# A change to a kernel

A Trainium2 kernel in raw Bass. Each change is traced through the code before it is run; then its result is given, and at the end why.

## The inputs

From the reference program:

~~~python
D_MODEL = 1024
BATCH = 1
SEQ = 512
DEPTH = 1
RET_HEADS = 4
RET_DK = 256
RET_DV = 512
RET_CHUNK = 128
RET_QK_W = RET_HEADS * RET_DK
RET_V_W = RET_HEADS * RET_DV
ATT_GROUPS = ((128, 1), (512, 4), (2048, 16))
N_ATT_GROUPS = len(ATT_GROUPS)
ATT_HEADS_PER_GROUP = 4
ATT_HEAD_DIM = 128
ATT_GROUP_W = ATT_HEADS_PER_GROUP * ATT_HEAD_DIM
N_ATT_HEADS = N_ATT_GROUPS * ATT_HEADS_PER_GROUP
REL_BUCKETS = 32
REL_MAX_DIST = 2048
D_FF = 4 * D_MODEL
N_BRANCHES = 2
RMS_EPS = 1e-6
GN_EPS = 1e-5
ROPE_BASE = 10000.0
IN_SIZES = ([RET_QK_W, RET_QK_W, RET_V_W, RET_V_W]
            + [ATT_GROUP_W] * (3 * N_ATT_GROUPS)
            + [D_MODEL] * N_BRANCHES)
IN_COLS = sum(IN_SIZES)
IN_OFFSETS = [sum(IN_SIZES[:i + 1]) for i in range(len(IN_SIZES) - 1)]
DEPTH_2 = 2
GRID_W = 64
CTX_LEN = 256
N_GROUPS = 4
GROUP_W = D_MODEL // N_GROUPS
HEAD_DIM = 64
N_HEADS = GROUP_W // HEAD_DIM
NA_WIN_ROWS = 8
NA_WIN_COLS = 16
SGU_CHUNK = 128
DIFF_QK_DIM = HEAD_DIM // 2
def setup_inputs(seed=0):
    out = dict(first_inputs(seed))
    for name, value in second_inputs(seed + 1).items():
        if name != "x":
            out[name + "_2"] = value
    return out
def setup_inputs(seed=0):
    import zlib
    import numpy as np
    out = dict(_drawn_inputs(seed))
    spreads = {}
    factors = {'norm1_g': 5.035,
     'ret_gn_g': 8.0,
     'ret_gn_b': 8.0,
     'norm2_g': 3.656,
     'norm1_g_2': 8.0,
     'norm2_g_2': 4.787,
     'na_rpb_2': 38.24,
     'sgu_ln_g_2': 8.0,
     'sgu_ln_b_2': 8.0,
     'sgu_b_2': 8.0,
     'diff_lq1_2': 8.0,
     'diff_lk1_2': 8.0,
     'diff_lq2_2': 8.0,
     'diff_lk2_2': 8.0,
     'diff_subln_g_2': 64.0,
     'final_g_2': 9.058}
    for name, (base, spread) in spreads.items():
        noise = np.random.default_rng([zlib.crc32(name.encode()), seed]).standard_normal(out[name].shape)
        drawn = base * np.exp(spread * noise) if base else spread * noise
        out[name] = __import__('jax').numpy.asarray(drawn.astype(out[name].dtype))
    for name, factor in factors.items():
        out[name] = (out[name] * factor).astype(out[name].dtype)
    return out
~~~

## The kernel

This version passes the check below. Parts that the changes do not touch are left out, as marked.

~~~python
from contextlib import ExitStack
import concourse.bass as bass
from concourse import mybir
F32 = mybir.dt.float32
F32R = mybir.dt.float32r
ALU = mybir.AluOpType
ACT = mybir.ActivationFunctionType
AX = mybir.AxisListType
P = 128
DM = 1024
KT = DM // P
S = 512
SC = 256
FF = 4 * DM
RET_HEADS, RET_DK, RET_DV = 4, 256, 512
# ... lines 16 to 21 left out
NEG = -1e30
# ... lines 23 to 25 left out
GW = 256
HD = 64
NA_ROWS, NA_COLS, GRID = 8, 16, 64
NB_DR, NB_W = 2 * NA_ROWS - 1, 128
NB_ROW = NB_DR * NB_W
DIFF_D = 32
LAM_INIT = (0.2, 0.8 - 0.6 * 0.7408182206817179)
# ... lines 33 to 49 left out
def bc(ap, n):
    return bass.AP(ap.tensor, ap.offset, [ap.ap[0], [0, n], *ap.ap[1:]])
def unit_plan():
# ... lines 53 to 57 left out
        n += count
    first["end"] = n
    results = [2 * i for i in range(n + 1)]
    with_ctx = [2] * n
# ... lines 62 to 68 stand in the diff
        n += 61
        first[f"end_{l}"] = n
# ... lines 71 to 76 stand in the diff
        first[name] = s
        s += sum(slots) * (3 if "body" in name else 1)
    assert first["w_in_0"] == 80 and s == 128, (first, s)
    return first
# ... lines 81 to 85 left out
        self.head, self.tile, self.ctx, self.group, self.pos, self.size = head, tile, of_ctx, group, pos, size
# ... lines 87 to 92 left out
def build(nc, d, out):
# ... lines 94 to 97 left out
    def R(n, sec=0):
        return RESULTS[n] if isinstance(n, int) else n * RATE[sec][0] + RATE[sec][1]
# ... lines 100 to 102 left out
    with ctx:
        def at(name, shape, dtype, offset):
            return nc.alloc_sbuf_tensor_at(name, shape, dtype, offset=offset)
        def sem(name):
            return ctx.enter_context(nc.semaphore(name))
# ... lines 108 to 112 left out
        X = at("X", [P, KT, S], F32, o)
# ... lines 114 to 124 left out
        eps_t = at("eps_t", [P, 3], F32, o + 2432)
# ... lines 126 to 146 left out
        H0 = o
        hs_hi = at("hs_hi", [P, KT, S], F32R, H0)
        hs_lo = at("hs_lo", [P, KT, S], F32R, H0 + 16384)
# ... lines 150 to 184 left out
        bias = at("bias", [P, 4 * S], F32, F1 + 69632)
# ... lines 186 to 191 left out
        F2 = F1 + 16384
# ... lines 193 to 198 left out
        CX = at("CX", [P, KT, SC], F32, CXO)
        c_tok = at("c_tok", [P, 2, DM], F32, F1 + 49152)
        hc_hi = at("hc_hi", [P, KT, SC], F32R, F1)
        hc_lo = at("hc_lo", [P, KT, SC], F32R, F1 + 8192)
        sgu = at("sgu", [P, 6, 512], F32, F2)
        fo = at("fo", [P, 2, S], F32, F2 + 12288)
        foc = at("foc", [P, 2, SC], F32, F2 + 16384)
        y_diff = at("y_diff", [P, 6, GW], F32, F2 + 12288)
# ... lines 207 to 215 stand in the diff
        y_ss = at("y_ss", [P, 6, 4], F32, Q2 + 37888)
        y_std = at("y_std", [P, 6, 4], F32, Q2 + 37984)
        ln_st = at("ln_st", [P, 6, 6], F32, Q2 + 38080)
        ln_mv = at("ln_mv", [P, 6, 2], F32, Q2 + 38240)
        ln_std = at("ln_std", [P, 6], F32, Q2 + 38304)
        ln_rstd = at("ln_rstd", [P, 6], F32, Q2 + 38336)
        den = at("den", [P, 2, 4], F32, Q2 + 38368)
        rden = at("rden", [P, 2, 4], F32, Q2 + 38400)
# ... lines 224 to 244 stand in the diff
        naq_lo = at("naq_lo", [P, 2, S], F32R, H0 + 4096)
# ... lines 246 to 260 stand in the diff
        PS = ctx.enter_context(nc.psum_tensor("psum", [P, 8, 512], F32))
        G = [PS[:, i, :] for i in range(4)]
        X0, X1, C0, C1 = (PS[:, i, :] for i in range(4, 8))
        X01 = PS[:, 4:6, :].rearrange("p b n -> p (b n)")[:, 0:768]
# ... lines 265 to 268 left out
        CB = [C0, C1]
# ... lines 270 to 276 left out
        hi_done, lo_done = sem("w_hi_done"), sem("w_lo_done")
        gemm_done, psum_free = sem("gemm_done"), sem("psum_free")
# ... lines 279 to 292 left out
        csq_ready, csq_used, x_scaled = sem("ctx_squares_ready"), sem("ctx_squares_used"), sem("x_scaled")
# ... lines 294 to 306 left out
        vrow2_in, lam_in, lam_dot, lam_exp = (sem(n_) for n_ in ("vrow2_in", "lam_in", "lam_dot", "lam_exp"))
        rpb_in, nb_out = [sem("rpb_in0"), sem("rpb_in1")], [sem("nb_out0"), sem("nb_out1")]
        ctx_in, ct_done, ct_read = sem("ctx_in"), sem("ct_done"), sem("ct_read")
        cc_in, rope2_in, ws_in, dft_in, ln_in, bb_in = (
            sem(n_) for n_ in ("cc_in", "rope2_in", "ws_in", "dft_in", "ln_in", "bb_in"))
        f1_done, u_evac, rot_done, rot_read, ws_done, wst_ready, f2_done, f2_read = (
            sem(n_) for n_ in ("f1_done", "u_evac", "rot_done", "rot_read", "ws_done", "wst_ready", "f2_done", "f2_read"))
        mv_ready, lnstd_ready, vn_ready, sg_done, sg_out = (
            sem(n_) for n_ in ("ln_stats", "ln_std_ready", "v_normed", "sgu_mm", "sgu_out"))
        (df_s, df_split, df_mx, df_e1, df_e2, df_comb, df_t, df_pt, df_pv, df_out, ss_ready, ystd_ready, yd_ready, df_hi,
         nq_split, nqhi_done, nk_hi, nk_split) = (
            sem(n_) for n_ in ("df_s1", "df_split", "df_max", "df_e1", "df_e2", "df_comb", "df_t", "df_pt", "df_pv", "df_out",
# ... lines 319 to 323 left out
        stacked, stacked_c = [sem("stacked0"), sem("stacked1")], sem("stacked_ctx")
        nb_dram = nc.dram_tensor("nb_scratch", [2, 4, GRID, NB_ROW], F32, kind="Internal").ap()
        wada2 = d["ada_w_2"].rearrange("l (k p) n -> l p k n", p=P)
        win2 = d["w_in_2"].rearrange("l (k p) n -> l p k n", p=P)
# ... lines 328 to 340 left out
        def feed(sp, load, w1, w2, n0, between=None):
# ... lines 342 to 359 left out
        def _(sp):
            def load(n, par, src, kt=KT):
                if not (isinstance(n, int) and n < 2):
                    sp.wait_ge(lo_done, n - 1)
                sp.dma_start(raw[par][:, 0:kt], src).then_inc(w_in[par], 16)
            def cols(w, c, k0=0, kt=KT):
                return w[:, k0:k0 + kt, bass.ds(c, 256)]
# ... lines 367 to 377 left out
            for j, name in enumerate(("diff_lq1_2", "diff_lk1_2", "diff_lq2_2", "diff_lk2_2")):
                sp.dma_start(lrow[:, j], bass.AP(d[name].tensor, 0, [[0, P], [DIFF_D, 2], [1, DIFF_D]])).then_inc(lam_in, 16)
# ... lines 380 to 402 left out
            with sp.Fori(1, RET_HEADS) as h:
                sp.wait_ge(s_masked, 4 * h)
                sp.dma_start(decay[:], d["decay"][bass.ds(h, 1)].rearrange("a p s -> (a p) s")).then_inc(decay_in, 16)
# ... lines 406 to 411 left out
            for p_ in range(2):
                n = FU["att0"] + 9 * p_
                for hh in range(2):
                    c = (2 * p_ + hh) * P
                    for g in range(GROUPS):
                        u = n + 6 * hh + g
                        sp.wait_ge(lo_done, u - 1)
                        for qk in range(2):
                            last = sp.dma_start(raw[u % 2][:, :, qk * P:(qk + 1) * P], wqk[:, :, g, qk, c:c + P])
                            last.then_inc(w_in[u % 2], 8 * 2)
# ... lines 422 to 426 left out
            for j in range(4):
                load(FU["att_out"] + j, j % 2, cols(wao, 256 * j, 0, 4), 4)
            for j in range(4):
                load(FU["w_o"] + j, j % 2, cols(wo, 256 * j))
            def load_context():
                sp.wait_ge(gemm_done, R(FU["ff"]))
                sp.dma_start(c_tok[:], d["ctx_2"].rearrange("b (t p) n -> p (b t) n", p=P)).then_inc(ctx_in, 16)
            feed(sp, load, wf1, wf2, FU["ff"], load_context)
# ... lines 435 to 474 stand in the diff
                for h in range(4):
                    for up in range(2):
                        src = bass.AP(nb_dram.tensor, (l * 4 + h) * GRID * NB_ROW + (1 - up) * NB_W + GRID - 1,
                                      [[NB_ROW - 1, GRID], [NB_W, NB_DR - 1], [1, GRID]])
# ... lines 479 to 490 left out
        def _(pe):
# ... lines 492 to 495 left out
            def gemm(n, par, act_hi, act_lo, kt=KT, tokens=None, ready=None, cact=None, cready=None, sec=0, inside=None, between=None, mid=None, c_first=False,
                     halves=(None, None)):
                pe.wait_ge(lo_done, n + 1)
                def contextual():
                    pe.wait_ge(psum_free, R(n - 2, sec) + (WITH_CTX[n - 2] if isinstance(n, int) else 3))
                    dst = CB[par]
                    for m in range(2):
# ... lines 503 to 513 left out
                        if m == 1:
                            mm.then_inc(gemm_done, 1)
# ... lines 516 to 520 left out
                if by_row_tile:
                    if not (isinstance(n, int) and n < 2):
                        pe.wait_ge(psum_free, R(n - 2, sec) + 2)
                    for k in range(kt):
                        pe.wait_ge(ready[0], ready[1](k))
                        for m in range(2):
                            mm = product(G[2 * par + m][:], w_hi[par][:, k, m * P:(m + 1) * P], w_lo[par][:, k, m * P:(m + 1) * P],
                                         act_hi[:, k, :], act_lo[:, k, :], k == 0, k == kt - 1)
                            if k == kt - 1:
                                mm.then_inc(gemm_done, 1)
# ... lines 531 to 556 left out
            tile_tok = lambda t: slice(P * t, P * t + P)
# ... lines 558 to 846 left out
            for l in range(2):
                wc = l == 0
                T = 6 if wc else 4
# ... lines 850 to 853 left out
                    norm_spread()
                    keep_warm(spare, 4)
                if not wc:
                    keep_warm(spare, 9)
# ... lines 858 to 864 stand in the diff
                         c_first=n + u == C_FIRST, halves=(None, hidden_under_context) if n + u == C_FIRST else (None, None),
                         mid=(lambda: norm_spread(C0, SC)) if not wc and u == 1 else None)
                    if u == 0:
                        if wc:
                            norm_spread()
                        else:
# ... lines 871 to 880 stand in the diff
                    src, tt = (fo, t) if t < 4 else (foc, t - 4)
                    for c in range(2):
# ... lines 883 to 914 stand in the diff
                    for g in range(4):
                        c_ = (t % 2) * GW + g * HD
                        mm = pe.matmul(G[1 + t // 2][:, c_:c_ + HD], wst[:, g, :], sgu[:, t, GW + g * HD:GW + (g + 1) * HD],
# ... lines 918 to 923 stand in the diff
                def df_score(i, it):
                    tok = slice(it.tile * P, (it.tile + 1) * P)
                    if it.pos == 0:
# ... lines 927 to 933 stand in the diff
                        t_ = 2 * it.head + half
                        q_ = (qcs if it.ctx else qs)[:, t_, tok]
                        for a_, b_ in ([(S, S + SC)] if it.ctx else [(0, SC), (SC, S + SC)] if half else [(0, S), (S, S + SC)]):
                            c_ = 768 * half + a_ - (S if it.ctx else 0)
                            mm = pe.matmul(S3[i % 2][:, c_:c_ + b_ - a_], q_, ks[:, t_, a_:b_], start=True, stop=True)
# ... lines 939 to 951 left out
                def na_score(i, it):
# ... lines 953 to 965 left out
                    a_ = 0 if it.ctx else S
                    product(dst[:, a_:a_ + SC], q_hi, q_lo, nakc_hi[rows, c, :], nakc_lo[rows, c, :], True, True).then_inc(na_s, 1)
# ... lines 968 to 1022 left out
        def _(act):
# ... lines 1024 to 1030 left out
            def hi_loop(base, k, i, per, kt=KT, rate=2):
                n0_ = base + k
# ... lines 1033 to 1207 left out
            for p_ in range(2):
# ... lines 1209 to 1218 left out
                for j in range(9):
                    hi(n + j + 1)
                    for m in range(2):
                        b_ = evac(n + j, (n + j) % 2, m)
# ... lines 1223 to 1258 left out
            for j in range(4):
                u = FU["att_out"] + j
                hi(u + 1, 4 if j < 3 else KT)
                for m in range(2):
                    q = 2 * j + m
                    b_ = evac(u, u % 2, m)
# ... lines 1265 to 1278 left out
            def hidden(b, n, p0, nxt, q, sec, nr, mf):
                for j in range(2):
# ... lines 1281 to 1287 left out
                    for r_ in range(nr):
                        act.wait_ge(psum_free, R(n + j, sec) + r_ + 1)
                        if r_ < 2:
                            act.copy(mid_hi[q][:, 2 * j + r_, :], r_t[r_][:]).then_inc(midhi_done, 1)
# ... lines 1292 to 1294 left out
            def feed_forward(n0, end, sec, nr, mf, ahead=None):
# ... lines 1296 to 1315 left out
                def last(j):
# ... lines 1317 to 1322 left out
            def context_tiles():
                for k in range(KT):
                    act.wait_ge(ct_done, k + 1)
                    act.copy(CX[:, k, :], (X0, C0)[k % 2][:, 0:SC]).then_inc(ct_read, 1)
# ... lines 1327 to 1332 left out
            for l in range(2):
                wc = l == 0
                T = 6 if wc else 4
                n = FU[f"w_in_{l}"]
                if not wc:
                    norm(x_tiles(FU["end_0"] - 4), (6, 7))
                    ctx_squares(R(FU["end_0"] - 1) + 3)
                norm_hi(mod2[l][:, 0, 0:8], hj, unit=None if wc else n + 1)
                hj += 1 if wc else 2
                fm = {0: (fo, foc), 1: (naq, naqc), 2: (nak, nakc), 6: (dfq, dfqc), 7: (dfk, dfkc)}
                for u in range(9):
                    if 0 < u < 8:
                        hi(n + u + 1)
# ... lines 1346 to 1382 stand in the diff
                def take_pt(i, it, done_t, pt_ok, pv):
                    act.wait_ge(done_t, i0 + i + 1)
                    if i0 + i:
                        act.wait_ge(pv, i0 + i)
                    nt = it.keys // P
                    act.copy(pt2[:, 0:nt, :], T2[:, 0:it.keys].rearrange("p (t n) -> p t n", t=nt)).then_inc(pt_ok, 1)
                def df_exps(i, it):
# ... lines 1390 to 1394 left out
                    for half, (dst, done) in enumerate(((sba[i % 2], df_e1), (sbb[i % 2], df_e2))):
                        act.activation(dst[:, 0:it.keys], S3[i % 2][:, 768 * half:768 * half + it.keys], ACT.Exp,
                                       bias=dneg[:, i % 2, half:half + 1],
                                       accum_out=dden[:, it.group % 2, half, it.pos:it.pos + 1]).then_inc(done, 1)
                df_exps(0, its[0])
                for i in range(N_):
                    if i + 1 < N_:
                        df_exps(i + 1, its[i + 1])
                    if i == N_ - 4:
                        act.copy(nak_hi[:], nak[:]).then_inc(nk_hi, 1)
                    elif i == N_ - 3:
                        act.copy(naq_hi[:], naq[:]).then_inc(nqhi_done, 1)
                    elif i == N_ - 2:
                        act.copy(nakc_hi[:], nakc[:]).then_inc(nk_hi, 1)
                        if wc:
                            act.copy(naqc_hi[:], naqc[:]).then_inc(nqhi_done, 1)
# ... lines 1411 to 1427 left out
                act.activation(y_std[:, 0:T, :], y_ss[:, 0:T, :], ACT.Sqrt, bias=eps_t[:, 0:1],
                               scale=1.0 / HD).then_inc(ystd_ready, 1)
# ... lines 1430 to 1464 left out
        def _(dve):
# ... lines 1466 to 1636 left out
            def rotate(n, t):
                dve.wait_ge(psum_free, R(n + 1 + t // 2))
                cos, sin = rope[:, 0, :], rope[:, 1, :]
                a, b = qk_raw[:, t, :], qk_raw[:, t + 1, :]
                dve.tensor_tensor(rope_t[0][:], b, sin, ALU.mult)
                dve.tensor_tensor(rope_t[1][:], b, cos, ALU.mult)
                dve.tensor_tensor(qk_rot[:, t, :], a, cos, ALU.mult)
                dve.tensor_tensor(qk_rot[:, t + 1, :], a, sin, ALU.mult)
                dve.drain()
                dve.tensor_tensor(qk_rot[:, t, :], qk_rot[:, t, :], rope_t[0][:], ALU.subtract)
                last = dve.tensor_tensor(qk_rot[:, t + 1, :], qk_rot[:, t + 1, :], rope_t[1][:], ALU.add)
                if t == 2:
                    last.then_inc(roped, 1)
                dve.drain()
# ... lines 1651 to 1770 left out
            def residual(n, par, j, nr, gates, sec=0, ahead_of_ctx=None):
                for r_ in range(nr):
# ... lines 1773 to 1779 left out
                    else:
                        for m in range(2):
                            q = 2 * j + m
                            last = dve.scalar_tensor_tensor(out=CX[:, q, :], in0=CB[par][:, 256 * m:256 * m + 256],
# ... lines 1784 to 1836 left out
            def feed_forward(n0, end, sec, nr, mf, gates, suffix):
                def part(name, k, i=None):
# ... lines 1839 to 1885 left out
            for l in range(2):
                wc = l == 0
                T = 6 if wc else 4
# ... lines 1889 to 1898 left out
                if wc:
                    diagonal(n_ms[:, 2, :], 4)
                    dve.wait_ge(rstd_ready, diag_count[0])
                    for k in range(KT):
                        last = dve.scalar_tensor_tensor(out=X[:, k, :], in0=X[:, k, :], scalar=vec1[:, 104 + k:105 + k], in1=X0[:],
                                                        op0=ALU.mult, op1=ALU.mult)
# ... lines 1905 to 1910 stand in the diff
                    if u == 1 and not wc:
                        norm_apply(CX, scale2[:, 0, 1, :], mod2[l][:, 1, 0:8], hj, hc_hi, hc_lo, SC, C0)
# ... lines 1913 to 1955 stand in the diff
                        u_ = sgu[:, 2 * tt:2 * tt + 2, g * HD:(g + 1) * HD]
                        src = G[1 + tt][:].rearrange("p (t n) -> p t n", t=2)[:, :, g * HD:(g + 1) * HD]
                        last = dve.scalar_tensor_tensor(out=u_, in0=src, scalar=vec3[:, 24 + 4 * l + g:25 + 4 * l + g], in1=u_,
                                                        op0=ALU.add, op1=ALU.mult)
                    last.then_inc(sg_out, 1)
# ... lines 1961 to 1963 left out
                def df_max(i, it):
                    dve.wait_ge(df_s, i0 + i + 1)
                    both = S3[i % 2].rearrange("p (h n) -> p h n", h=2)[:, :, 0:it.keys]
                    dve.tensor_reduce(dneg[:, i % 2, :], both, AX.X, ALU.max, negate=True).then_inc(df_mx, 1)
                def df_mix(i, it):
# ... lines 1969 to 1975 left out
                    dve.scalar_tensor_tensor(out=p1, in0=sbb[i % 2][:, 0:it.keys], scalar=drec[:, 1:2], in1=p1,
                                             op0=ALU.mult, op1=ALU.add).then_inc(df_comb, 1)
                def items_before(it):
                    return sum(x.size for x in its if x.pos == 0 and x.group <= it.group)
                def take(it, exps, sums, pv, dst, outs):
                    r_ = rden[:, it.group % 2, 0:it.size]
# ... lines 1982 to 1985 left out
                    dve.tensor_tensor(dst, O2[:, 0:it.size * HD].rearrange("p (t n) -> p t n", t=it.size),
                                      bass.AP(r_.tensor, r_.offset, [*r_.ap, [0, HD]]), ALU.mult).then_inc(outs, 1)
# ... lines 1988 to 1992 left out
                def df_squares(it):
                    t0 = 4 if it.ctx else 0
                    dst = df_dst(it)
                    dve.tensor_tensor(y_sq[:, 0:it.size, :], dst, dst, ALU.mult)
                    dve.drain()
                    return dve.tensor_reduce(y_ss[:, t0:t0 + it.size, it.head], y_sq[:, 0:it.size, :], AX.X, ALU.add)
                df_max(0, its[0])
# ... lines 2000 to 2005 stand in the diff
                        df_take(its[i - 1])
                def mask_bias(h):
                    dve.tensor_tensor(na_bias[:, h], na_bias[:, h], bc(na_mask[:], NB_DR - 1), ALU.add)
# ... lines 2009 to 2023 left out
                dve.tensor_tensor(nak_lo[:], nak[:], nak_hi[:].bitcast(F32), ALU.subtract).then_inc(nk_split, 1)
                dve.wait_ge(nqhi_done, 2 * l + 1)
                dve.tensor_tensor(naq_lo[:], naq[:], naq_hi[:].bitcast(F32), ALU.subtract).then_inc(nq_split, 1)
                dve.wait_ge(nk_hi, 2 * l + 2)
                dve.tensor_tensor(nakc_lo[:], nakc[:], nakc_hi[:].bitcast(F32), ALU.subtract).then_inc(nk_split, 1)
# ... lines 2029 to 2034 left out
                for i in range(N_):
                    if i == 0 and wc:
                        dve.wait_ge(nqhi_done, 2)
                        dve.tensor_tensor(naqc_lo[:], naqc[:], naqc_hi[:].bitcast(F32), ALU.subtract).then_inc(nq_split, 1)
                    if 3 <= i < 3 + len(first_of):
                        last = df_squares(first_of[i - 3])
                        if i - 3 == len(first_of) - 1:
                            last.then_inc(ss_ready, 1)
# ... lines 2043 to 2056 left out
                dve.tensor_tensor(yv, yv, bass.AP(rv_.tensor, rv_.offset, [*rv_.ap, [0, HD]]), ALU.mult).then_inc(yd_ready, 1)
# ... lines 2058 to 2140 left out
    half = RET_DK // 2
# ... lines 2142 to 2151 left out
    for col in range(1024):
# ... lines 2153 to 2158 left out
        for col in range(256):
# ... lines 2160 to 2184 left out
    col = np.arange(GRID)
    start = np.clip(col - NA_COLS // 2, 0, GRID - NA_COLS)
    inside = (col[None, :] >= start[:, None]) & (col[None, :] < start[:, None] + NA_COLS)
    c["na_mask"] = np.tile(np.where(inside, 0.0, NEG), (2, 1)).astype(f)
# ... lines 2189 to 2207 left out
~~~

## The check

Each version is built for the chip and then run in the instruction-level simulator with its race detector on. The run must end, and the outputs must be finite and agree with the reference within bounds. A version can fail by a data race, a semaphore race, a deadlock, NaN or inf, wrong values, a read of memory that it has not written, or a refusal by the build. The simulator fills memory that was never written with NaN and refuses most reads of bytes that still belong to an earlier tile.

## Change 1, to the kernel above

~~~diff
--- before.py
+++ after.py
@@ -62,7 +62,7 @@
     for l in range(2):
         first[f"w_in_{l}"] = n
         for u in range(9):
-            with_ctx.append(3 if l == 0 or u in (2, 3, 7, 8) else 2)
+            with_ctx.append(3 if l == 0 or COLUMN[u] in (2, 3, 7, 8) else 2)
         first[f"w_out_{l}"] = n + 9
         first[f"ff_{l}"] = n + 13
         with_ctx += [3 - l] * 52
@@ -71,6 +71,7 @@
     for u in range(len(results) - 1, n):
         results.append(results[-1] + with_ctx[u])
     return first, results, with_ctx
+COLUMN = [0, 6, 7, 5, 4, 8, 1, 2, 3]
 def ada_starts():
     first, s = {}, 32
     for name, slots in ADA_SLOTS.items():
@@ -207,9 +208,10 @@
         y_fo = at("y_fo", [P, 2, S], F32, F2 + 18432)
         y_foc = at("y_foc", [P, 2, SC], F32, F2 + 22528)
         Q2 = F2 + 24576
-        naq, nak, dfq, dfk = (at(nm, [P, 2, S], F32, Q2 + 4096 * i) for i, nm in enumerate(("naq", "nak", "dfq", "dfk")))
-        naqc, nakc, dfqc, dfkc = (at(nm, [P, 2, SC], F32, Q2 + 16384 + 2048 * i)
-                                  for i, nm in enumerate(("naqc", "nakc", "dfqc", "dfkc")))
+        naq, nak, dfq = (at(nm, [P, 2, S], F32, Q2 + 4096 * i) for i, nm in enumerate(("naq", "nak", "dfq")))
+        dfk_all = at("dfk_all", [P, 2, S + SC], F32, Q2 + 12288)
+        dfk, dfkc = dfk_all[:, :, 0:S], dfk_all[:, :, S:S + SC]
+        naqc, nakc, dfqc = (at(nm, [P, 2, SC], F32, Q2 + 18432 + 2048 * i) for i, nm in enumerate(("naqc", "nakc", "dfqc")))
         nav = at("nav", [P, 6, GW], F32, Q2 + 24576)
         dfv = at("dfv", [P, 6, GW], F32, Q2 + 30720)
         y_sq = at("y_sq", [P, 4, HD], F32, Q2 + 36864)
@@ -224,21 +226,20 @@
         dden = at("dden", [P, 2, 2, 4], F32, Q2 + 38432)
         dneg = at("dneg", [P, 2, 2], F32, Q2 + 38496)
         drec = at("drec", [P, 2], F32, Q2 + 38528)
-        dfk_lo = at("dfk_lo", [P, 2, S], F32R, Q2 + 12288)
-        dfkc_lo = at("dfkc_lo", [P, 2, SC], F32R, Q2 + 22528)
-        dfkc_hi = at("dfkc_hi", [P, 2, SC], F32R, Q2 + 38560)
+        dfk_lo_all = at("dfk_lo_all", [P, 2, S + SC], F32R, Q2 + 12288)
         subln = at("subln", [P, HD], F32, Q2 + 40608)
         na_mask = at("na_mask", [P, GRID], F32, Q2 + 40864)
-        dft = at("dft", [P, 2, 4, S], F32, H0)
+        dft = at("dft", [P, 2, 4, S // 2 + 1], F32, H0)
         u_f = at("u_f", [P, 6, 2, GW], F32, H0 + 16384)
-        rope2 = at("rope2", [P, 2, S], F32, H0 + 28672)
+        rope2 = at("rope2", [P, 2, S], F32, F2 + 18432)
         ws = at("ws", [P, 4, P], F32, H0 + 32768)
         wst = at("wst", [P, 4, P], F32, H0 + 34816)
-        ln_gb = at("ln_gb", [P, 2, GW], F32, H0 + 36864)
+        ln_gb = at("ln_gb", [P, 2, GW], F32, F2 + 22528)
         cc = at("cc", [P, 2 * P], F32, H0 + 39424)
-        rotm = at("rotm", [P, P], F32, H0 + 40448)
-        rot_t = [at(f"rot_t{i}", [P, S], F32, H0 + 40960 + 2048 * i) for i in range(2)]
-        dfk_hi = at("dfk_hi", [P, 2, S], F32R, H0 + 43008)
+        rotm = at("rotm", [P, P], F32, Q2 + 41120)
+        rot_t = at("rot_t", [P, S], F32, Q2 + 41632)
+        f_odd = at("f_odd", [P, 3, S // 2], F32, H0 + 12288)
+        dfk_hi_all = at("dfk_hi_all", [P, 2, S + SC], F32R, H0 + 43008)
         sbb = [at("sbb0", [P, 768], F32, H0 + 25600), at("sbb1", [P, 768], F32, Q2 + 41120)]
         na_bias = at("na_bias", [P, 4, NB_DR - 1, GRID], F32, H0 + 28672)
         naq_hi = at("naq_hi", [P, 2, S], F32R, H0)
@@ -246,15 +247,15 @@
         naqc_hi = at("naqc_hi", [P, 2, SC], F32R, H0 + 8192)
         naqc_lo = at("naqc_lo", [P, 2, SC], F32R, H0 + 10240)
         nak_hi = at("nak_hi", [P, 2, S], F32R, Q2 + 8192)
-        nakc_hi = at("nakc_hi", [P, 2, SC], F32R, Q2 + 20480)
+        nakc_hi = at("nakc_hi", [P, 2, SC], F32R, Q2 + 22528)
         nak_lo = at("nak_lo", [P, 2, S], F32R, Q2 + 4096)
-        nakc_lo = at("nakc_lo", [P, 2, SC], F32R, Q2 + 18432)
+        nakc_lo = at("nakc_lo", [P, 2, SC], F32R, Q2 + 20480)
         sba = [at(f"sba{i}", [P, 768], F32, H0 + 16384 + 3072 * i) for i in range(2)]
         pt2 = at("pt2", [P, 6, P], F32, H0 + 22528)
         dfq_hi = at("dfq_hi", [P, 2, S], F32R, F1 + 85152)
         dfqc_hi = at("dfqc_hi", [P, 2, SC], F32R, F1 + 89248)
         dfq_lo = at("dfq_lo", [P, 2, S], F32R, Q2 + 8192)
-        dfqc_lo = at("dfqc_lo", [P, 2, SC], F32R, Q2 + 20480)
+        dfqc_lo = at("dfqc_lo", [P, 2, SC], F32R, Q2 + 22528)
         qs = at("qs", [P, 8, S], F32R, 8320)
         ks = at("ks", [P, 8, S + SC], F32R, 8320 + 16384)
         qcs = at("qcs", [P, 8, SC], F32R, 8320 + 40960)
@@ -435,40 +436,44 @@
             for l in range(2):
                 n = FU[f"w_in_{l}"]
                 for j in range(9):
-                    load(n + j, (n + j) % 2, cols(win2[l], 256 * j))
-                sp.wait_ge(gemm_done, R(n + 9))
-                sp.dma_start(cc[:], d["cc"]).then_inc(cc_in, 16)
-                sp.dma_start(rotm[:], d["rotm"]).then_inc(cc_in, 16)
-                sp.dma_start(rope2[:], d["rope2"]).then_inc(rope2_in, 16)
-                sp.dma_start(ws[:], d["sgu_w_2"][l].rearrange("g p q -> p g q")).then_inc(ws_in, 16)
-                for half in range(2):
-                    sp.dma_start(dft[:, half], d["dft"][half].rearrange("(t p) n -> p t n", p=P)).then_inc(dft_in, 16)
-                for half, name in enumerate(("sgu_ln_g_2", "sgu_ln_b_2")):
-                    sp.dma_start(ln_gb[:, half], bass.AP(d[name].tensor, l * GW, [[0, P], [1, GW]])).then_inc(ln_in, 16)
-                sp.dma_start(subln[:], bass.AP(d["diff_subln_g_2"].tensor, l * HD, [[0, P], [1, HD]])).then_inc(ln_in, 16)
-                sp.dma_start(na_mask[:], d["na_mask"]).then_inc(ln_in, 16)
+                    load(n + j, (n + j) % 2, cols(win2[l], 256 * COLUMN[j]))
+                    if j == 4:
+                        sp.wait_ge(gemm_done, R(n + 2))
+                        sp.dma_start(rotm[:], d["rotm"]).then_inc(rope2_in, 16)
+                        sp.dma_start(rope2[:], d["rope2"]).then_inc(rope2_in, 16)
+                        for half, name in enumerate(("sgu_ln_g_2", "sgu_ln_b_2")):
+                            sp.dma_start(ln_gb[:, half], bass.AP(d[name].tensor, l * GW, [[0, P], [1, GW]])).then_inc(ln_in, 16)
+                        sp.dma_start(subln[:], bass.AP(d["diff_subln_g_2"].tensor, l * HD, [[0, P], [1, HD]])).then_inc(ln_in, 16)
+                        sp.dma_start(na_mask[:], d["na_mask"]).then_inc(ln_in, 16)
                 def stack(dst, c0, w, src, quads, a, half, landed):
                     r0, t0 = 64 * a + 32 * half, 2 * a + half
                     for q in quads:
                         sp.dma_start(dst[32 * q:32 * q + 32, t0:8:4, c0:c0 + w].bitcast(F32),
                                      src[r0:r0 + 32].bitcast(F32)).then_inc(landed, 16)
-                sp.wait_ge(df_split, 4 * l + 3)
+                sp.wait_ge(lo_done, n + 9)
+                sp.wait_ge(df_split, 2 if l == 0 else 4)
                 for a in range(2):
                     for half in range(2):
-                        stack(ks, 0, S, dfk_hi, (0, 1), a, half, stacked[a])
-                        stack(ks, 0, S, dfk_lo, (2, 3), a, half, stacked[a])
                         stack(qs, 0, S, dfq_hi, (0, 2), a, half, stacked[a])
                         stack(qs, 0, S, dfq_lo, (1, 3), a, half, stacked[a])
-                        stack(ks, S, SC, dfkc_hi, (0, 1), a, half, stacked[a])
-                        stack(ks, S, SC, dfkc_lo, (2, 3), a, half, stacked[a])
+                sp.wait_ge(gemm_done, R(n + 9))
+                sp.dma_start(cc[:], d["cc"]).then_inc(cc_in, 16)
+                sp.dma_start(ws[:], d["sgu_w_2"][l].rearrange("g p q -> p g q")).then_inc(ws_in, 16)
+                for half in range(2):
+                    sp.dma_start(dft[:, half], d["dft"][half].rearrange("(t p) n -> p t n", p=P)[:, :, 0:S // 2 + 1]
+                                 ).then_inc(dft_in, 16)
+                sp.wait_ge(df_split, 3 if l == 0 else 5)
+                for a in range(2):
+                    for half in range(2):
+                        stack(ks, 0, S + SC, dfk_hi_all, (0, 1), a, half, stacked[a])
+                        stack(ks, 0, S + SC, dfk_lo_all, (2, 3), a, half, stacked[a])
                 if l == 0:
-                    sp.wait_ge(df_split, 4)
                     for a in range(2):
                         for half in range(2):
                             stack(qcs, 0, SC, dfqc_hi, (0, 2), a, half, stacked_c)
                             stack(qcs, 0, SC, dfqc_lo, (1, 3), a, half, stacked_c)
                 sp.wait_ge(sg_out, 3 if l == 0 else 5)
-                sp.wait_ge(rot_read, 4 * l + 4)
+                sp.wait_ge(f2_read, 3 if l == 0 else 5)
                 if l == 0:
                     for stored in nb_out:
                         sp.wait_ge(stored, 64)
@@ -858,7 +863,7 @@
                 for u in range(9):
                     has = WITH_CTX[n + u] == 3
                     x0, c0 = (hs0 + 8, hs0) if wc else (hs0, hs0 + 8)
-                    gemm(n + u, (n + u) % 2, hs_hi, hs_lo, tokens=tile_tok if u in (3, 4, 5, 8) else None,
+                    gemm(n + u, (n + u) % 2, hs_hi, hs_lo, tokens=tile_tok if COLUMN[u] in (3, 4, 5, 8) else None,
                          ready=(hs_ready, lambda k: x0 + k + 1) if u == 0 else None,
                          cact=(hc_hi, hc_lo) if has else None,
                          cready=(hs_ready, lambda k: c0 + k + 1) if u == (0 if wc else 2) else None,
@@ -871,10 +876,20 @@
                             ctx_sums(C0)
                     if wc:
                         ada_turns("w_in_0", u)
+                    if 4 <= u < 8:
+                        j = u - 4
+                        if j == 0:
+                            pe.wait_ge(psum_free, R(n + 3))
+                            pe.wait_ge(rope2_in, 32 * (l + 1))
+                            if wc:
+                                pe.wait_ge(x_scaled, 1)
+                        else:
+                            pe.wait_ge(rot_read, 4 * l + j)
+                        pe.matmul(X0[:], rotm[:], (dfq, dfk)[j // 2][:, j % 2, :], start=True, stop=True).then_inc(rot_done, 1)
                 pe.wait_ge(psum_free, R(n + 9))
                 if wc:
                     pe.wait_ge(ada_evac, 24)
-                pe.wait_ge(cc_in, 32 * (l + 1))
+                pe.wait_ge(cc_in, 16 * (l + 1))
                 for t in range(T):
                     if t >= 4:
                         pe.wait_ge(u_evac, 6 * l + t - 3)
@@ -883,32 +898,11 @@
                         mm = pe.matmul(G[t % 4][:, 256 * c:256 * c + 256], src[:, c, tt * P:(tt + 1) * P], cc[:],
                                        start=True, stop=True)
                     mm.then_inc(f1_done, 1)
-                if wc:
-                    pe.wait_ge(x_scaled, 1)
-                for j in range(4):
-                    src = (dfq, dfk)[j // 2]
-                    pe.matmul((X0, X1, C0, C1)[j][:], rotm[:], src[:, j % 2, :], start=True, stop=True).then_inc(rot_done, 1)
                 pe.wait_ge(ws_in, 16 * (l + 1))
                 pe.wait_ge(u_evac, 6 * l + T)
                 for g in range(4):
                     mm = pe.transpose(G[0][:, g * P:(g + 1) * P], ws[:, g, :], ident[:])
                 mm.then_inc(ws_done, 1)
-                pe.wait_ge(dft_in, 32 * (l + 1))
-                for c in range(2):
-                    pe.wait_ge(rot_read, 4 * l + c + 1)
-                    for t in range(4):
-                        for half in range(2):
-                            mm = pe.matmul((X0, X1)[c][:], u_f[:, t, c, half * P:(half + 1) * P], dft[:, half, t, :],
-                                           start=t + half == 0, stop=t == 3 and half == 1)
-                    mm.then_inc(f2_done, 1)
-                if wc:
-                    pe.wait_ge(rot_read, 3)
-                    for c in range(2):
-                        for t in range(2):
-                            for half in range(2):
-                                mm = pe.matmul(C0[:, 256 * c:256 * c + 256], u_f[:, 4 + t, c, half * P:(half + 1) * P],
-                                               dft[:, half, t, 0:S:2], start=t + half == 0, stop=t == 1 and half == 1)
-                    mm.then_inc(f2_done, 1)
                 pe.wait_ge(wst_ready, l + 1)
                 pe.wait_ge(vn_ready, l + 1)
                 for t in range(T):
@@ -918,6 +912,21 @@
                                        start=True, stop=True)
                     if t % 2:
                         mm.then_inc(sg_done, 1)
+                pe.wait_ge(dft_in, 32 * (l + 1))
+                pe.wait_ge(rot_read, 4 * l + 4)
+                for c in range(2):
+                    for half, (a_, b_, n0_, n1_) in enumerate(((0, 257, 0, 257), (257, 512, 1, 256))):
+                        for t in range(4):
+                            mm = pe.matmul((X0, X1)[c][:, a_:b_], u_f[:, t, c, half * P:(half + 1) * P], dft[:, half, t, n0_:n1_],
+                                           start=t == 0, stop=t == 3)
+                    mm.then_inc(f2_done, 1)
+                if wc:
+                    for c in range(2):
+                        for half, (a_, b_, n0_, n1_) in enumerate(((0, 129, 0, 257), (129, 256, 2, 256))):
+                            for t in range(2):
+                                mm = pe.matmul(C0[:, 256 * c + a_:256 * c + b_], u_f[:, 4 + t, c, half * P:(half + 1) * P],
+                                               dft[:, half, t, n0_:n1_:2], start=t == 0, stop=t == 1)
+                    mm.then_inc(f2_done, 1)
                 pe.wait_ge(sg_out, 3 * l + T // 2)
                 pe.wait_ge(f2_read, 3 * l + T // 2)
                 i0, g0 = att_items(l)[1:]
@@ -927,7 +936,7 @@
                         if it.ctx:
                             pe.wait_ge(stacked_c, 256)
                         else:
-                            pe.wait_ge(stacked[it.head % 2], 384 * (l + 1))
+                            pe.wait_ge(stacked[it.head % 2], 256 * (l + 1))
                     if i >= 2:
                         pe.wait_ge(df_e2, i0 + i - 1)
                     for half in range(2):
@@ -1346,37 +1355,45 @@
                     if u == 1 and not wc:
                         root(2)
                         norm_hi(mod2[l][:, 1, 0:8], hj - 1, hc_hi, SC)
-                    par = (n + u) % 2
+                    col, par = COLUMN[u], (n + u) % 2
                     for i, r_ in enumerate((2, 0, 1) if n + u == C_FIRST else range(WITH_CTX[n + u])):
                         act.wait_ge(gemm_done, R(n + u) + i + 1)
                         b_ = result_bank(par, r_)
-                        if u in fm:
-                            dst = fm[u][0][:, r_, :] if r_ < 2 else fm[u][1][:]
+                        if col in fm:
+                            dst = fm[col][0][:, r_, :] if r_ < 2 else fm[col][1][:]
                             act.activation(dst, b_[:] if r_ < 2 else b_[:].rearrange("p (m s) -> p m s", m=2), ACT.Copy,
-                                           scale={1: HD ** -0.5, 6: DIFF_D ** -0.5}.get(u, 1.0)).then_inc(psum_free, 1)
-                        elif u in (4, 5):
-                            act.activation(sgu[:, 2 * r_:2 * r_ + 2, GW * (u - 4):GW * (u - 3)],
+                                           scale={1: HD ** -0.5, 6: DIFF_D ** -0.5}.get(col, 1.0)).then_inc(psum_free, 1)
+                        elif col in (4, 5):
+                            act.activation(sgu[:, 2 * r_:2 * r_ + 2, GW * (col - 4):GW * (col - 3)],
                                            b_[:].rearrange("p (t n) -> p t n", t=2), ACT.Gelu_apprx_tanh).then_inc(psum_free, 1)
                         else:
-                            act.copy((nav if u == 3 else dfv)[:, 2 * r_:2 * r_ + 2, :],
+                            act.copy((nav if col == 3 else dfv)[:, 2 * r_:2 * r_ + 2, :],
                                      b_[:].rearrange("p (t n) -> p t n", t=2)).then_inc(psum_free, 1)
+                    if u == 4:
+                        act.wait_ge(mv_ready, l + 1)
+                        act.activation(ln_std[:, 0:T], ln_mv[:, 0:T, 1], ACT.Sqrt, bias=eps_t[:, 0:1]).then_inc(lnstd_ready, 1)
+                    elif u == 5:
+                        if wc:
+                            act.copy(dfqc_hi[:], dfqc[:]).then_inc(df_hi, 1)
+                    elif u == 6:
+                        act.wait_ge(rot_read, 4 * l + 2)
+                        act.copy(dfq_hi[:], dfq[:]).then_inc(df_hi, 1)
+                act.wait_ge(rot_read, 4 * l + 4)
+                act.copy(dfk_hi_all[:], dfk_all[:]).then_inc(df_hi, 1)
                 for t in range(T):
                     act.wait_ge(f1_done, 6 * l + t + 1)
                     act.copy(u_f[:, t], G[t % 4][:].rearrange("p (c n) -> p c n", c=2)).then_inc(u_evac, 1)
                 act.wait_ge(ws_done, l + 1)
                 act.copy(wst[:], G[0][:].rearrange("p (g n) -> p g n", g=4)).then_inc(wst_ready, 1)
-                act.wait_ge(mv_ready, l + 1)
-                act.activation(ln_std[:, 0:T], ln_mv[:, 0:T, 1], ACT.Sqrt, bias=eps_t[:, 0:1]).then_inc(lnstd_ready, 1)
-                for j, (whole, part) in enumerate(((dfq, dfq_hi), (dfk, dfk_hi), (dfkc, dfkc_hi), (dfqc, dfqc_hi))[0:4 if wc else 3]):
-                    if j < 2:
-                        act.wait_ge(rot_read, 4 * l + 2 * j + 2)
-                    act.copy(part[:], whole[:]).then_inc(df_hi, 1)
                 for c in range(2):
                     act.wait_ge(f2_done, 3 * l + c + 1)
-                    act.copy(y_fo[:, c, :], (X0, X1)[c][:]).then_inc(f2_read, 1)
+                    act.copy(f_odd[:, c, 0:255], (X0, X1)[c][:, 257:512])
+                    act.copy(y_fo[:, c, 0:257], (X0, X1)[c][:, 0:257]).then_inc(f2_read, 1)
                 if wc:
                     act.wait_ge(f2_done, 3)
-                    act.mul(y_foc[:], C0[:].rearrange("p (c s) -> p c s", c=2), 2.0 ** 0.5).then_inc(f2_read, 1)
+                    both = C0[:].rearrange("p (c s) -> p c s", c=2)
+                    act.mul(f_odd[:, 2, 0:254].rearrange("p (c s) -> p c s", c=2), both[:, :, 129:256], 2.0 ** 0.5)
+                    act.mul(y_foc[:, :, 0:129], both[:, :, 0:129], 2.0 ** 0.5).then_inc(f2_read, 1)
                 its, i0, g0 = att_items(l)
                 N_ = len(its)
                 first_of = [it for it in its if it.pos == 0]
@@ -1905,6 +1922,45 @@
                     last.then_inc(x_scaled, 1)
                 else:
                     ctx_diag(C0)
+                def gate_stats():
+                    dve.wait_ge(psum_free, R(n + 4))
+                    for t in range(T):
+                        dve.bn_stats(ln_st[:, t, :], sgu[:, t, GW:2 * GW])
+                    dve.drain()
+                    for t in range(T):
+                        last = dve.bn_aggr(ln_mv[:, t, :], ln_st[:, t, :])
+                    last.then_inc(mv_ready, 1)
+                def rotate(j):
+                    src = (dfq, dfk)[j // 2][:, j % 2, :]
+                    dve.wait_ge(rope2_in, 32 * (l + 1))
+                    dve.wait_ge(rot_done, 4 * l + j + 1)
+                    dve.tensor_tensor(rot_t[:], X0[:], rope2[:, 1, :], ALU.mult)
+                    dve.tensor_tensor(src, src, rope2[:, 0, :], ALU.mult)
+                    dve.drain()
+                    dve.tensor_tensor(src, src, rot_t[:], ALU.add).then_inc(rot_read, 1)
+                    dve.drain()
+                def split(j, whole, lo_, hi_):
+                    dve.wait_ge(df_hi, 3 * l + j + 1)
+                    dve.tensor_tensor(lo_[:], whole[:], hi_[:].bitcast(F32), ALU.subtract).then_inc(df_split, 1)
+                def gate_norm():
+                    dve.wait_ge(lnstd_ready, l + 1)
+                    dve.wait_ge(ln_in, 64 * (l + 1))
+                    dve.reciprocal(ln_rstd[:, 0:T], ln_std[:, 0:T])
+                    dve.tensor_scalar(subln[:], subln[:], 1.0 - LAM_INIT[l], None, ALU.mult)
+                    dve.drain()
+                    for t in range(T):
+                        dve.tensor_scalar(sgu[:, t, GW:], sgu[:, t, GW:], ln_mv[:, t, 0:1], ln_rstd[:, t:t + 1],
+                                          ALU.subtract, ALU.mult)
+                    dve.drain()
+                    v_ = sgu[:, 0:T, GW:]
+                    dve.tensor_tensor(v_, v_, bc(ln_gb[:, 0, :], T), ALU.mult)
+                    dve.drain()
+                    dve.tensor_tensor(v_, v_, bc(ln_gb[:, 1, :], T), ALU.add).then_inc(vn_ready, 1)
+                def mirrored(dst, odd, n_):
+                    even = dst[:, 1:n_]
+                    back = dst[:, 2 * n_ - 1:2 * n_]
+                    dve.tensor_tensor(bass.AP(back.tensor, back.offset, [back.ap[0], [-1, n_ - 1]]), even, odd, ALU.subtract)
+                    dve.tensor_tensor(even, even, odd, ALU.add)
                 for u in range(9):
                     if 0 < u < 8:
                         lo(n + u + 1, (n + u + 1) % 2)
@@ -1913,43 +1969,22 @@
                         hj += 1
                     if wc:
                         ada_part("w_in_0", u)
-                dve.wait_ge(psum_free, R(n + 6))
-                for t in range(T):
-                    dve.bn_stats(ln_st[:, t, :], sgu[:, t, GW:2 * GW])
-                dve.drain()
-                for t in range(T):
-                    last = dve.bn_aggr(ln_mv[:, t, :], ln_st[:, t, :])
-                last.then_inc(mv_ready, 1)
+                    if u == 4:
+                        gate_stats()
+                    elif u == 5:
+                        rotate(0)
+                        if wc:
+                            split(0, dfqc, dfqc_lo, dfqc_hi)
+                    elif u == 6:
+                        rotate(1)
+                        gate_norm()
+                    elif u == 7:
+                        rotate(2)
+                        split(1 if wc else 0, dfq, dfq_lo, dfq_hi)
+                rotate(3)
+                split(2 if wc else 1, dfk_all, dfk_lo_all, dfk_hi_all)
                 if wc:
                     ada_take2(23, 1)
-                dve.wait_ge(psum_free, R(n + 9))
-                dve.wait_ge(rope2_in, 16 * (l + 1))
-                for j in range(4):
-                    src = (dfq, dfk)[j // 2][:, j % 2, :]
-                    dve.wait_ge(rot_done, 4 * l + j + 1)
-                    if j >= 2:
-                        dve.drain()
-                    dve.tensor_tensor(rot_t[j % 2][:], (X0, X1, C0, C1)[j][:], rope2[:, 1, :], ALU.mult)
-                    dve.tensor_tensor(src, src, rope2[:, 0, :], ALU.mult)
-                    dve.drain()
-                    dve.tensor_tensor(src, src, rot_t[j % 2][:], ALU.add).then_inc(rot_read, 1)
-                for j, (whole, lo_, hi_) in enumerate(((dfq, dfq_lo, dfq_hi), (dfk, dfk_lo, dfk_hi), (dfkc, dfkc_lo, dfkc_hi),
-                                                       (dfqc, dfqc_lo, dfqc_hi))[0:4 if wc else 3]):
-                    dve.wait_ge(df_hi, 4 * l + j + 1)
-                    dve.tensor_tensor(lo_[:], whole[:], hi_[:].bitcast(F32), ALU.subtract).then_inc(df_split, 1)
-                dve.wait_ge(lnstd_ready, l + 1)
-                dve.wait_ge(ln_in, 64 * (l + 1))
-                dve.reciprocal(ln_rstd[:, 0:T], ln_std[:, 0:T])
-                dve.tensor_scalar(subln[:], subln[:], 1.0 - LAM_INIT[l], None, ALU.mult)
-                dve.drain()
-                for t in range(T):
-                    dve.tensor_scalar(sgu[:, t, GW:], sgu[:, t, GW:], ln_mv[:, t, 0:1], ln_rstd[:, t:t + 1],
-                                      ALU.subtract, ALU.mult)
-                dve.drain()
-                v_ = sgu[:, 0:T, GW:]
-                dve.tensor_tensor(v_, v_, bc(ln_gb[:, 0, :], T), ALU.mult)
-                dve.drain()
-                dve.tensor_tensor(v_, v_, bc(ln_gb[:, 1, :], T), ALU.add).then_inc(vn_ready, 1)
                 for tt in range(T // 2):
                     dve.wait_ge(sg_done, 3 * l + tt + 1)
                     for g in range(4):
@@ -2000,6 +2035,13 @@
                 df_max(1, its[1])
                 for i in range(N_):
                     df_mix(i, its[i])
+                    if i < T // 2:
+                        dve.wait_ge(f2_read, 3 * l + i + 1)
+                        if i < 2:
+                            mirrored(y_fo[:, i], f_odd[:, i, 0:255], 256)
+                        else:
+                            for c in range(2):
+                                mirrored(y_foc[:, c], f_odd[:, 2, 127 * c:127 * c + 127], 128)
                     if i + 2 < N_:
                         df_max(i + 2, its[i + 2])
                     if i and its[i - 1].pos == its[i - 1].size - 1:
~~~

### Trace

1. Hunks in order.
 - `unit_plan` sets context counts through `COLUMN = [0, 6, 7, 5, 4, 8, 1, 2, 3]`.
 - `dfk` and `dfkc` become views of `dfk_all`; naqc, nakc and dfqc shift by 2048.
 - `dfk_lo_all` and `dfk_hi_all` merge buffers. `dft` shrinks to 257 columns. `rope2` and `ln_gb` move to F2, `rotm` and `rot_t` to Q2, and `f_odd` is new.
 - SP: constants load at j == 4; the qs stack goes early and the ks stack uses 768 columns; the last wait becomes `f2_read`.
 - PE: token layout by column; rotations go into X0 after units 4 to 7; cc, f1, ws, sgu, then a half-width f2.
 - `stacked` threshold becomes 256.
 - ACT: evacuation by `col`; the Sqrt and the dfqc and dfq hi copies move into the loop, the dfk one stays after it; `f_odd` is written.
 - DVE: helpers, stages spread over u = 4..7, and `mirrored` in the attention loop.

2. Column order. At l=1 the context units are u with COLUMN[u] in (2,3,7,8), so u = 2, 5, 7, 8. `cready` is still tested at u == 2, which has context, and `hc_hi` is built at u == 1. The bank wait `R(n - 2, sec) + WITH_CTX[n - 2]` reads the same table. Token layout falls on u = 3, 4, 5, 8, matching the evacuations into `sgu`, `dfv` and `nav`. `COLUMN` is bound just after `unit_plan`; the call itself is not printed.

3. Layout in Q2. `dfk_all` takes 2*768*4 = 6144 bytes, 12288 to 18432; naqc is at 18432, nakc at 20480, dfqc at 22528, ending 24576, where `nav` starts. In-place partners agree: `dfk_lo_all` 12288, `dfqc_lo` 22528, `nakc_lo` 20480. `nakc_hi` at 22528 lies on dfqc, dead once the qcs stack has landed (`stacked_c, 256`).

4. Does `rope2` (F2+18432, 4096 bytes) meet `y_fo` too early? ACT writes `y_fo` after `f2_done`, and PE issues f2 after `rot_read, 4 * l + 4`, the last reader of rope2. `ln_gb` lies on `y_foc`; its reader ends at `vn_ready`, which PE awaits before sgu and hence before f2. `fo`/`foc` end at 18432. Any unprinted norm temporary in F2 cannot be judged; the DMA waits for `gemm_done, R(n + 2)`.

5. H0. `dft` is 2*4*257*4 = 8224 bytes, loaded after `gemm_done, R(n + 9)`, so hs_hi is dead. `f_odd` is 12288 to 15360: clear of `naqc_lo` (ends 12288) and `u_f` (starts 16384). `naq_hi` and `naqc_hi` overlay dft later, on ACT, which has already waited for every `f2_done`. `na_bias` (28672 to 43008) no longer covers rope2 or rot_t; ws, wst and cc are dead by `sg_out`. `dfk_hi_all` ends at H0+49152; F1's base is not printed, and the first 16 KiB of F1 hold hc, dead by then.

6. Early qs stack. qs covers 8320 to 24704, the bottom of a 49152-byte range that equals two raw, two w_hi and two w_lo buffers of 8192. If raw comes first, `lo_done, n + 9` ends its last reader, since lo follows hi. ks and qcs still wait for `gemm_done, R(n + 9)`. The raw offsets are left out.

7. Semaphore totals. `stacked[a]`: per half 4 q DMAs and 4 k DMAs, two halves, 16*16 = 256: agrees. `stacked_c`: 16 DMAs, 256. rope2_in 2*16 = 32 per layer; cc_in 16; ln_in 64. df_split: l=0 gives dfqc 1, dfq 2, dfk 3; l=1 gives 4, 5; SP waits 2/4 then 3/5. df_hi: `3 * l + j + 1` gives 1, 2, 3, then 4, 5, in ACT's copy order. f2_read: 3, then 5.

8. Is there a cycle among the interleaved stages?
 - u=4: ACT runs hi(n+5), evacuates, waits `mv_ready`. DVE runs lo(n+5), then `gate_stats` on `psum_free, R(n + 4)`, met by unit 3, whose column 5 is the half that bn_stats reads.
 - u=5: DVE does lo(n+6), then rotate(0), needing rot_done 1 from after gemm n+4. PE after gemm n+5 waits rot_read 1. `split(0, ...)` needs ACT's copy after unit 5, whose weights were split in u=4.
 - u=6: ACT waits rot_read 2 after having issued hi(n+7); DVE's lo(n+7) is thus fed, and rot_done 2 comes after gemm n+5. `lnstd_ready` came at u=4.
 - u=7: rotate(2) needs rot_done 3, after gemm n+6 and rot_read 2; then df_hi from ACT's u=6.
 - End: rotate(3), rot_read 4, dfk copy, split.
 No wait points backward.

9. X0. For l=0, PE waits `x_scaled, 1`; for l=1 the spread's readers finished before unit 0's `ready` counts. Later matmuls wait for `rot_read`, and `rotate` ends in a drain before rot_t is rewritten. dfq and dfk are both written by units 1 and 2, and `psum_free, R(n + 3)` covers them. Which bank `ada_turns` uses between these matmuls is left out; the old code ran it without a printed `x_scaled` wait, which suggests another bank than X0 but does not prove it.

10. Half-width f2. Main: columns 0:257 take 257 cosines, 257:512 take 1:256, 255 columns. Context: 0:257:2 gives 129, 2:256:2 gives 127. Groups follow one another in the bank with disjoint columns; the Trainium skill's PSUM page says `first_mm` clears bits, not data, so the finished first group survives. The f32 width stays within 512. X1 and C0 are free by `psum_free, R(n + 9)` and `ada_evac`.

11. Mirror. `back` starts at 511, step -1, count 255: 511 to 257, receiving even − odd for n = 1..255; columns 0 and 256 have zero sine. Context: 255 to 129, count 127. The earlier sum of both halves was even + odd, so the signs hold, and 2.0 ** 0.5 is applied to both parts. f_odd row 2 holds 254 = 2*127 values.

12. Ordering around `mirrored`. ACT's `f_odd` copy carries no increment, but the next ACT copy does; the Trainium skill states ScalarE's queue is strict FIFO, and the read waits `f2_read, 3 * l + i + 1`. The second DVE op overwrites `even`, which the first read: write-after-read on one in-order engine, where the DVE page says the next op starts after the pipe empties. Its stale case is read-after-write; the second op reads `even`, which the first only read. Neither has a two-port mode that would disturb the in-place form.

13. Who reads `y_fo` later? The consumer lines are left out, but `df_max(i + 2, ...)` increments df_mx after mirrored(i), and ACT's exponentials depend on that score chain; PE follows ACT. Everything after attention is therefore behind the mirror.

14. sgu. The matmuls now precede f2, in G[1..3], freed by `u_evac, 6 * l + T`; wst and vn are awaited. The gate half of unit 4 is covered for DVE through sg_done, since PE waited `psum_free, R(n + 9)`. The names `rotate` and `split` rebind in the DVE scope; the printed earlier `rotate` belongs to the finished first part, and no other `split` is printed.

15. Weighing. No printed line yields a failure. The riskiest new access is `mirrored` on `y_fo` and `f_odd`, closed by `dve.wait_ge(f2_read, 3 * l + i + 1)`; next come X0 beside the unseen ada turns and the unseen occupants of F2 and Q2 at j == 4, where a race would be the likely fault. The forecast is a pass.

Verdict before the run: it passes the check (chance of passing: 71 in 100).

### Result

The version passed the check. It also gave the right result on a Trainium2 chip.

## Why change 1 passed

A near version failed with a data race:

~~~text
RaceCondition: Single-core race (core 0)
READ(hc_lo_155) without proper synchronization with prior op WRITE(dfk_hi_all_196) which is Activation instruction #570, but this READ is only synchronized with Activation instructions through #566.
Prior Instruction I-14546 : ACT TensorCopy out=[dt.float32r@dfk_hi_all_196_set+512:[[1536, 128], [768, 2], [1, 256]]] in=[dt.float32@dfk_all_165_set+512:[[1536, 128], [768, 2], [1, 256]]]  update:S[df_hi]++1
[cut]
~~~

From that version to this one (the hunks that bear on the fault; 7 others are left out):

~~~diff
--- before.py
+++ after.py
@@ -1376,5 +1374,4 @@
                         act.activation(ln_std[:, 0:T], ln_mv[:, 0:T, 1], ACT.Sqrt, bias=eps_t[:, 0:1]).then_inc(lnstd_ready, 1)
                     elif u == 5:
-                        act.copy(dfkc_hi[:], dfkc[:]).then_inc(df_hi, 1)
                         if wc:
                             act.copy(dfqc_hi[:], dfqc[:]).then_inc(df_hi, 1)
@@ -1383,5 +1380,5 @@
                         act.copy(dfq_hi[:], dfq[:]).then_inc(df_hi, 1)
                 act.wait_ge(rot_read, 4 * l + 4)
-                act.copy(dfk_hi[:], dfk[:]).then_inc(df_hi, 1)
+                act.copy(dfk_hi_all[:], dfk_all[:]).then_inc(df_hi, 1)
                 for t in range(T):
                     act.wait_ge(f1_done, 6 * l + t + 1)
~~~

The tightest place is `dfk_hi_all` (`H0 + 43008`, 6144 bytes). The near run's message shows that it shares bytes with `hc_lo` (`F1 + 8192`), the low half of the context activations, which the context products of these nine units read. F1's base is not printed. If F1 is H0 + 32768 (likely: hs_lo ends there), hc_lo spans H0 + 40960 to 49152 and contains all of dfk_hi_all.

The near version ran `act.copy(dfkc_hi[:], dfkc[:])` at `u == 5`. The message's output pattern, offset 512 with `[768, 2], [1, 256]`, is exactly that slice of dfk_hi_all. Context products of later units (columns 1, 2 and 3 at l=0, columns 2 and 3 at l=1) still read hc_lo, and the flagged read was synchronised only through ACT #566, not #570. Which unit's read it was is not named.

The passing version deletes that copy and writes the whole buffer after the loop with `act.copy(dfk_hi_all[:], dfk_all[:])`. By then ACT has passed `act.wait_ge(gemm_done, R(n + u) + i + 1)` for u = 8, whose column 3 carries context in both layers, so the last hc read is complete. The rule, that a shared byte may be rewritten only after its readers finish, comes from the message and the code. In the kernel before the change, `dfkc_hi` had its own bytes at `Q2 + 38560`.

The trace in hindsight. Step 5 touched the deciding place: "the first 16 KiB of F1 hold hc, dead by then" is true, but it quoted no closing line, which is the u = 8 `gemm_done` wait. Step 15 instead ranked `mirrored` riskiest.

Step 12 is false in "the next op starts after the pipe empties": the Trainium skill's VectorE page adds that a next op that is not held starts earlier. Its write-after-read conclusion loses that ground.

Step 14 mislabels "the gate half of unit 4": unit 4 is column 4 and fills `sgu[:, :, 0:GW]`, the half that `u_` reads, while the half that `gate_stats` and `gate_norm` use is column 5, from unit 3. The wait it cites does cover unit 4's half.

The other counts hold on recount: 256 for `stacked[a]`, 257 and 255 columns in the main f2, 129 and 127 in the context one, and the ends 24576 and 43008.

Steps 4, 6, 9 and 13 rested on left-out lines (F2 temporaries, raw offsets, the ada bank, the y_fo reader). The simulator pass settles these for the simulator; the chip gave the right result.

To carry over. When split buffers are merged into one and a copy into part of it moves earlier, find what else holds those bytes and check that the writer has waited for the last reader, here the context products still using `hc_lo`.
